# A change to a kernel

A Trainium2 kernel in Tile. Each change is traced through the code before it is run; then its result is given, and at the end why.

## The inputs

From the reference program:

~~~python
D_MODEL = 1024
BATCH = 1
SEQ = 1024
DEPTH = 2
N_MIXERS = 2
EPS = 1e-6
ATTN_HEADS = 16
ATTN_KV_HEADS = 4
ATTN_HEAD_DIM = D_MODEL // ATTN_HEADS
ATTN_GROUP = ATTN_HEADS // ATTN_KV_HEADS
WINDOW = 128
BLOCK = 128
ROPE_THETA = 500000.0
ROPE_DIM = ATTN_HEAD_DIM // 4
Q_W = ATTN_HEADS * ATTN_HEAD_DIM
KV_W = ATTN_KV_HEADS * ATTN_HEAD_DIM
MEM_LEN = 256
MEM_HEADS = 4
MEM_HEAD_DIM = 128
MEM_W = MEM_HEADS * MEM_HEAD_DIM
LRU_WIDTH = D_MODEL
LRU_BLOCKS = 8
LRU_BLOCK_DIM = LRU_WIDTH // LRU_BLOCKS
LRU_C = 8.0
CONV_WIDTH = 4
CONV_LEFT = (CONV_WIDTH - 1) // 2
ATTN_IN_W = Q_W + 2 * KV_W + MEM_W
LRU_IN_W = 2 * LRU_WIDTH + MEM_W
MIX_OUT_W = Q_W + MEM_W
D_FF = 4 * D_MODEL
NEG = -1e30
DEPTH_2 = 1
HEAD_DIM = 64
SB_HEADS = 8
SW_HEADS = 8
SW_KV_HEADS = 2
SB_WIDTH = SB_HEADS * HEAD_DIM
SW_WIDTH = SW_HEADS * HEAD_DIM
SW_KV_WIDTH = SW_KV_HEADS * HEAD_DIM
MIX_WIDTH = SB_WIDTH + SW_WIDTH
RMS_EPS = 1e-6
NEG_INF = -1e30
_drawn_inputs = setup_inputs
def setup_inputs(seed=0):
    out = dict(first_inputs(seed))
    for name, value in second_inputs(seed + 1).items():
        if name != "x":
            out[name + "_2"] = value
    return out
def setup_inputs(seed=0):
    import zlib
    import numpy as np
    out = dict(_drawn_inputs(seed))
    spreads = {}
    factors = {'mem_norm': 8.0,
     'attn_sinks': 8.0,
     'lru_ba': 8.0,
     'lru_bx': 8.0,
     'b_ada_2': 8.0,
     'norm_g_2': 8.0,
     'sinks_2': 64.0,
     'final_g_2': 27.767}
    for name, (base, spread) in spreads.items():
        noise = np.random.default_rng([zlib.crc32(name.encode()), seed]).standard_normal(out[name].shape)
        drawn = base * np.exp(spread * noise) if base else spread * noise
        out[name] = __import__('jax').numpy.asarray(drawn.astype(out[name].dtype))
    for name, factor in factors.items():
        out[name] = (out[name] * factor).astype(out[name].dtype)
    return out
~~~

## The kernel

This version passes the check below. Parts that the changes do not touch are left out, as marked.

~~~python
import math
from contextlib import ExitStack, nullcontext
import numpy as np
import concourse.bass as bass
import concourse.tile as tile
from concourse import mybir
from concourse.masks import make_identity
from concourse._compat import with_exitstack
F32 = mybir.dt.float32
F32R = mybir.dt.float32r
BF16 = mybir.dt.bfloat16
I32 = mybir.dt.int32
AF = mybir.ActivationFunctionType
ALU = mybir.AluOpType
AX = mybir.AxisListType
PSUM = bass.MemoryType.PSUM
DRAM = bass.MemoryType.DRAM
P = 128
D = 1024
S = 1024
KC = D // P
NB = S // P
HT = 512
ML = 256
EPS = 1e-6
NEG = -1e30
HD = 64
TWO_PI_A = 6.28125
TWO_PI_B = float(np.float32(1.93500518798828125e-3))
TWO_PI_C = float(2 * math.pi - TWO_PI_A - TWO_PI_B)
MAGIC = 12582912.0
VEC = {}
# ... lines 33 to 37 left out
NVEC = _o
@with_exitstack
def net_kernel(ctx: ExitStack, tc: tile.TileContext, xT, memT, vecs, pos, sinks, invf, mask0, maskc, alibi,
               w_memk, w_memv, w_attn, w_mq, w_out, w_up, w_down, w_lru, w_gate, w_in2, w_out2, w_ada, outT):
    nc = tc.nc
    pe, act, dve, pool = nc.tensor, nc.scalar, nc.vector, nc.gpsimd
    cp = ctx.enter_context(tc.tile_pool(name="cp", bufs=1))
    wp = ctx.enter_context(tc.tile_pool(name="wp", bufs=1))
    dp = ctx.enter_context(tc.tile_pool(name="dp", bufs=1, space=DRAM))
    hp = ctx.enter_context(tc.tile_pool(name="hp", bufs=1, side="right"))
    class Tags:
        def __init__(self, pool_, bufs):
            self.pool, self.bufs = pool_, bufs
        def tile(self, shape, dt, tag, name):
            return self.pool.tile(shape, dt, tag=tag, name=name, bufs=self.bufs.get(tag, 2))
    n_name = [0]
    psp = Tags(ctx.enter_context(tc.tile_pool(name="ps", bufs=1, space=PSUM)), {"mm": 2, "S": 3, "tr": 2, "po": 1})
    turn = [0]
    def bank(base):
        tag = ("mm", "S", "tr", "mm", "S", "tr", "S")[turn[0] % 7]
        turn[0] += 1
        return psp.tile([P, 512], F32, tag, nm(base))
    def gate_bank(base):
        tag = ("S", "tr", "S", "tr", "S")[turn[0] % 5]
        turn[0] += 1
        return psp.tile([P, 512], F32, tag, nm(base))
    def nm(base):
        n_name[0] += 1
        return f"{base}_{n_name[0]}"
    ident = cp.tile([P, P], F32, tag="ident", name="ident")
    make_identity(nc, ident)
    ones = cp.tile([P, P], F32, tag="ones", name="ones")
    dve.memset(ones, 1.0)
    vec = cp.tile([P, NVEC], F32, tag="vec", name="vec")
    nc.scalar.dma_start(vec, vecs)
    def ahead(n):
        return tc.high_priority(offset=n) if n else nullcontext()
    def V(key, i):
        return vec[:, VEC[key] + i:VEC[key] + i + 1]
    def split(hi, lo, src, hi_eng=None):
        if hi_eng is dve:
            dve.tensor_copy(hi, src)
        else:
            act.copy(hi, src)
        dve.tensor_tensor(out=lo, in0=src, in1=hi.bitcast(F32), op=ALU.subtract)
    def weight(src, n=1024, hi_eng=None):
        raw = wp.tile([P, 1024], F32, tag="wr", name=nm("wr"), bufs=3)
        nc.sync.dma_start(raw[:, :n], src)
        hi = wp.tile([P, 1024], F32R, tag="wh", name=nm("wh"), bufs=4)
        lo = wp.tile([P, 1024], F32R, tag="wl", name=nm("wl"), bufs=4)
        split(hi[:, :n], lo[:, :n], raw[:, :n], hi_eng)
        return hi, lo
    def mm3(out, terms, start=True, stop=True):
        n = len(terms)
        for i, (lh, ll, rh, rl) in enumerate(terms):
            pe.matmul(out, lh, rh, start=start and i == 0, stop=False)
            pe.matmul(out, lh, rl, start=False, stop=False)
            pe.matmul(out, ll, rh, start=False, stop=stop and i == n - 1)
    def hs(th):
        return slice(th * HT, th * HT + HT)
    class Sums:
        def __init__(self, tmp, n=HT):
            self.tmp, self.n, self.acc = tmp, n, None
        def add(self, c, src):
            n = self.n
            if self.acc is None:
                self.acc = self.tmp.tile([P, HT], F32, tag="ac", name=nm("acc"))
                act.activation(self.acc[:, :n], src, AF.Square)
                return
            sq = self.tmp.tile([P, HT], F32, tag="sq", name=nm("sq"))
            act.activation(sq[:, :n], src, AF.Square)
            e = dve if c == KC - 1 else pool
            e.tensor_tensor(out=self.acc[:, :n], in0=self.acc[:, :n], in1=sq[:, :n], op=ALU.add)
        def total(self, psp):
            ps = psp.tile([P, 512], F32, tag="po", name=nm("psn"))
            for j in range(self.n // P):
                pe.matmul(ps[:, 2 * j:2 * j + 1], self.acc[:, j * P:j * P + P], ones[:, 0:1], start=True, stop=True)
            return ps
    class Sums2:
        def __init__(self, tmp, psp, g2):
            self.tmp, self.n, self.psp, self.g2, self.ps = tmp, HT, psp, g2, None
        def add(self, c, src):
            if self.ps is None:
                self.ps = self.psp.tile([P, 512], F32, tag="po", name=nm("psn"))
            sq = self.tmp.tile([P, HT], F32, tag="sq", name=nm("sq"))
            act.activation(sq, src, AF.Square)
            for j in range(4):
                pe.matmul(self.ps[:, 2 * j:2 * j + 2], sq[:, j * P:j * P + P], self.g2[:, c, :],
                          start=c == 0 and j == 0, stop=c == KC - 1, skip_group_check=True)
        def total(self, psp):
            return self.ps
    def rstd(out, var, t, r0):
        act.activation(t, var, AF.Sqrt)
        dve.reciprocal(r0, t)
        dve.tensor_tensor(out=t, in0=r0, in1=r0, op=ALU.mult)
        dve.tensor_tensor(out=t, in0=t, in1=var, op=ALU.mult)
        dve.tensor_scalar(out=t, in0=t, scalar1=-0.5, scalar2=1.5, op0=ALU.mult, op1=ALU.add)
        dve.tensor_tensor(out=out, in0=r0, in1=t, op=ALU.mult)
    def spread(r, n, tmp, psp):
        dg = tmp.tile([P, 512], F32, tag="sq", name=nm("dg"))
        for j in range(n // P):
            dve.tensor_scalar(out=dg[:, j * P:j * P + P], in0=ident, scalar1=r[:, j:j + 1], scalar2=None, op0=ALU.mult)
        pr = psp.tile([P, 512], F32, tag="po", name=nm("psr"))
        pe.matmul(pr[:, :n], ones, dg[:, :n], start=True, stop=True)
        return pr
    def norm_r(sums, tmp, psp, rtile, first=False, rtile2=None, keep=None):
        n = sums.n
        nt = n // P
        ps = sums.total(psp)[:, :2 * nt].rearrange("p (j a) -> p j a", a=2)
        st = cp.tile([P, 6, 4], F32, tag="nst", name=nm("nst"), bufs=2)
# ... lines 148 to 162 left out
    def h_tiles():
        hh = [hp.tile([P, S], F32R, tag=f"hh{c}", name=nm("hh")) for c in range(KC)]
        hl = [hp.tile([P, S], F32R, tag=f"hl{c}", name=nm("hl")) for c in range(KC)]
        return hh, hl
    def norm_h(x, hh, hl, th, sums, tmp, rp, psp, gain, shift=None, first=False):
        r = rp.tile([P, HT], F32, tag="R", name=nm("R"))
# ... lines 169 to 172 left out
        else:
            r1 = tmp.tile([P, HT], F32, tag="ru", name=nm("R1"))
            norm_r(sums, tmp, psp, r1, True, r)
        for c in range(KC):
            hr = tmp.tile([P, HT], F32, tag="hr", name=nm("hr"))
# ... lines 178 to 189 left out
    mixh = [dp.tile([P, 12, S], F32R, tag=f"mixh{l}", name=f"mixh{l}") for l in range(3)]
    mixl = [dp.tile([P, 12, S], F32R, tag=f"mixl{l}", name=f"mixl{l}") for l in range(3)]
    mkh_d = [dp.tile([P, 4, ML], F32R, tag=f"mkh{l}", name=f"mkhd{l}") for l in range(2)]
    mkl_d = [dp.tile([P, 4, ML], F32R, tag=f"mkl{l}", name=f"mkld{l}") for l in range(2)]
    mv_d = [dp.tile([P, 2, 512], F32, tag=f"mv{l}", name=f"mvd{l}") for l in range(2)]
    x_d = [dp.tile([P, KC, S], F32, tag=f"xd{l}", name=f"xd{l}") for l in range(2)]
    def down_groups(x, order, load_u, pieces, up, psp, sums, after_half):
        for gi, g in enumerate(order):
            us = load_u(gi, g)
# ... lines 199 to 225 left out
    def add_x(x, c, th, ps):
        xs = x[c][:, hs(th)]
        dve.tensor_tensor(out=xs, in0=xs, in1=ps, op=ALU.add)
    def mix_loader(l, upool):
        def load(gi, g):
            us = []
            for k in range(4):
                if gi < 2:
                    uh = hp.tile([P, S], F32R, tag=f"hh{4 * gi + k}", name=nm("uh"))
                    ul = hp.tile([P, S], F32R, tag=f"hl{4 * gi + k}", name=nm("ul"))
                else:
                    uh = upool.tile([P, S], F32R, tag="uh", name=nm("uh"))
                    ul = upool.tile([P, S], F32R, tag="ul", name=nm("ul"))
                nc.sync.dma_start(uh.bitcast(F32), mixh[l][:, g * 4 + k, :].bitcast(F32))
                nc.sync.dma_start(ul.bitcast(F32), mixl[l][:, g * 4 + k, :].bitcast(F32))
                us.append((uh, ul))
            return us
        return load
    def mem_units(l, hh, hl, pieces, tp, psp, order, qtag=("mqh", "mql")):
        sc = 1.0 / math.sqrt(128.0)
        heads = {}
        def part_a(h, th):
            if h not in heads:
                wh, wl = weight(pieces[h])
                mkh = tp.tile([P, ML], F32R, tag="mkh", name=nm("mkh"))
                mkl = tp.tile([P, ML], F32R, tag="mkl", name=nm("mkl"))
                mv = tp.tile([P, 2, P], F32, tag="mv", name=nm("mv"))
                nc.sync.dma_start(mkh.bitcast(F32), mkh_d[l][:, h, :].bitcast(F32))
                nc.sync.dma_start(mkl.bitcast(F32), mkl_d[l][:, h, :].bitcast(F32))
                nc.sync.dma_start(mv, mv_d[l][:, :, h * P:h * P + P])
                heads[h] = (wh, wl, mkh, mkl, mv)
            wh, wl, mkh, mkl, mv = heads[h]
            ps = psp.tile([P, HT], F32, tag="mm", name=nm("psq"))
            mm3(ps, [(wh[:, k * P:k * P + P], wl[:, k * P:k * P + P], hh[k][:, hs(th)], hl[k][:, hs(th)])
                     for k in range(KC)])
            qh = tp.tile([P, HT], F32R, tag=qtag[0], name=nm("mqh"))
            ql = tp.tile([P, HT], F32R, tag=qtag[1], name=nm("mql"))
            split(qh, ql, ps)
            mx = tp.tile([P, 4], F32, tag="st", name=nm("mx"))
            p = tp.tile([P, 4, ML], F32, tag="mP", name=nm("mp"))
            sm = tp.tile([P, 4], F32, tag="st", name=nm("sm"))
            for u in range(2):
                s2 = psp.tile([P, 2, ML], F32, tag="S", name=nm("ms"))
                for j in range(2):
                    t = 2 * u + j
                    mm3(s2[:, j, :], [(qh[:, t * P:t * P + P], ql[:, t * P:t * P + P], mkh, mkl)])
                mxu = mx[:, 2 * u:2 * u + 2]
                dve.reduce_max(mxu, s2, axis=AX.X)
                dve.tensor_scalar(out=mxu, in0=mxu, scalar1=-sc, scalar2=None, op0=ALU.mult)
                for j in range(2):
                    t = 2 * u + j
                    act.activation(p[:, t, :], s2[:, j, :], AF.Exp, bias=mx[:, t:t + 1], scale=sc,
                                   accum_out=sm[:, t:t + 1])
            dve.reciprocal(sm, sm)
            for t in range(4):
                dve.tensor_scalar(out=p[:, t, :], in0=p[:, t, :], scalar1=sm[:, t:t + 1], scalar2=None, op0=ALU.mult)
            return p, mv
        def part_b(h, th, p, mv):
            pts = []
            for m in range(2):
                pt = psp.tile([P, 512], F32, tag="tr", name=nm("mtr"))
                for t in range(4):
                    pe.transpose(pt[:, t * P:t * P + P], p[:, t, m * P:m * P + P], ident)
                pts_ = tp.tile([P, 512], F32, tag="pt", name=nm("mpt"))
                if m == 0:
                    act.copy(pts_, pt)
                else:
                    dve.tensor_copy(pts_, pt)
                pts.append(pts_)
            po = psp.tile([P, HT], F32, tag="po", name=nm("mo"))
            for m in range(2):
                pe.matmul(po, mv[:, m, :], pts[m], start=m == 0, stop=m == 1)
            oh = tp.tile([P, HT], F32R, tag="stgh", name=nm("moh"))
            ol = tp.tile([P, HT], F32R, tag="stgl", name=nm("mol"))
            split(oh, ol, po)
            nc.sync.dma_start(mixh[l][:, 8 + h, hs(th)].bitcast(F32), oh.bitcast(F32))
            nc.sync.dma_start(mixl[l][:, 8 + h, hs(th)].bitcast(F32), ol.bitcast(F32))
        return [(lambda h=h, th=th: part_a(h, th), lambda r, h=h, th=th: part_b(h, th, *r)) for h, th in order]
    sk = cp.tile([P, 32], F32, tag="sk", name="sk")
    nc.scalar.dma_start(sk, sinks)
    nsk = cp.tile([P, 32], F32, tag="nsk", name="nsk")
    dve.tensor_scalar(out=nsk, in0=sk, scalar1=-1.0, scalar2=None, op0=ALU.mult)
    def sink_softmax(tp, pst, p, ks, nk):
        nmx = tp.tile([P, 4], F32, tag="st", name=nm("nmx"))
        dve.scalar_tensor_tensor(out=nmx, in0=pst, scalar=-1.0, in1=ks[0], op0=ALU.mult, op1=ALU.min)
        es = tp.tile([P, 4], F32, tag="st", name=nm("es"))
        dve.tensor_tensor(out=es, in0=ks[1], in1=nmx, op=ALU.add)
        act.activation(es, es, AF.Exp)
        sm = tp.tile([P, 4], F32, tag="st", name=nm("sm"))
# ... lines 315 to 326 left out
    hh, hl = h_tiles()
    with tc.tile_pool(name="s0", bufs=1) as tp, \
            tc.tile_pool(name="s0t", bufs=2) as tk, tc.tile_pool(name="s0r", bufs=2) as rp:
        tk = Tags(tk, {"sq": 3, "hr": 2})
        mem = tp.tile([P, KC, ML], F32, tag="mem", name="mem")
        for q in range(4):
            (nc.sync if q % 2 else nc.scalar).dma_start(mem[:, 2 * q:2 * q + 2, :], memT[:, 2 * q:2 * q + 2, :])
        xs = [tp.tile([P, S], F32, tag=f"x{c}", name=f"xs{c}") for c in range(KC)]
        memh = tp.tile([P, KC, ML], F32R, tag="memh", name="memh")
        meml = tp.tile([P, KC, ML], F32R, tag="meml", name="meml")
# ... lines 337 to 343 left out
        rm = rp.tile([P, ML], F32, tag="Rm", name="rmem")
        rcol = tp.tile([P, 2], F32, tag="rcol", name="rcol")
        norm_r(msum, tk, psp, rm, keep=rcol)
        for l in range(2):
            mkh = tp.tile([P, 4, ML], F32R, tag="mkh", name=nm("mkh"))
            mkl = tp.tile([P, 4, ML], F32R, tag="mkl", name=nm("mkl"))
            for h in range(4):
# ... lines 351 to 357 left out
                mk = tk.tile([P, ML], F32, tag="mk", name=nm("mk"))
# ... lines 359 to 362 left out
            mv = tp.tile([P, 2, 512], F32, tag="mv", name=nm("mv"))
# ... lines 364 to 377 left out
    C16 = cp.tile([P, NB, 16], F32, tag="C16", name="C16")
    S16 = cp.tile([P, NB, 16], F32, tag="S16", name="S16")
    posi = cp.tile([P, NB], I32, tag="posi", name="posi")
    nc.gpsimd.dma_start(posi, pos)
    invs = cp.tile([P, 8], F32, tag="invs", name="invs")
    nc.gpsimd.dma_start(invs, invf)
    posf = cp.tile([P, NB], F32, tag="posf", name="posf")
    dve.tensor_copy(posf, posi)
    ang = cp.tile([P, NB, 8], F32, tag="ang", name="ang")
    kk = cp.tile([P, NB, 8], F32, tag="kk", name="kk")
    tg = cp.tile([P, NB, 8], F32, tag="tg", name="tg")
# ... lines 389 to 402 left out
    msk = cp.tile([P, 384], F32, tag="msk", name="msk")
    nc.gpsimd.dma_start(msk, mask0)
    with tc.tile_pool(name="a0", bufs=1, reuse_waits="tile") as tp_:
        T = Tags(tp_, {"q": 12, "st": 12, "pt": 4, "mP": 1})
        gs = {}
        def proj_a(g, t):
            if g not in gs:
                gs[g] = ([weight(w_attn[g * 4 + q], 768) for q in range(4)],
                         T.tile([P, 2, S], F32R, "ks", nm("ks")), T.tile([P, NB, HD], F32, "vr", nm("vr")), [])
            ws, ks, vr, qs = gs[g]
            ps = psp.tile([P, 512], F32, tag="mm", name=nm("psp"))
# ... lines 414 to 416 left out
            row = T.tile([P, 384], F32, "row", nm("row"))
# ... lines 418 to 422 left out
            ta = T.tile([P, 5, 16], F32, "ta", nm("ta"))
            tb = T.tile([P, 5, 16], F32, "tb", nm("tb"))
# ... lines 425 to 429 left out
            rs = T.tile([P, 6, 2, HD], F32R, "rs", nm("rs"))
# ... lines 431 to 437 left out
        def proj_b(g, t, rs):
            ws, ks, vr, qs = gs[g]
            pq = psp.tile([P, 512], F32, tag="tr", name=nm("pq"))
            for j in range(4):
                pe.transpose(pq[:, j * P:j * P + P], rs[:, j, :, :].rearrange("p a d -> p (a d)").bitcast(F32), ident)
            qt = T.tile([P, 4, P], F32R, "q", nm("qt"))
            act.copy(qt.rearrange("p j t -> p (j t)"), pq)
            pk = psp.tile([P, 512], F32, tag="tr", name=nm("pk"))
            for j in range(2):
                pe.transpose(pk[:, j * P:j * P + P], rs[:, 4 + j, :, :].rearrange("p a d -> p (a d)").bitcast(F32), ident)
            dve.tensor_copy(ks[:, :, t * P:t * P + P], pk[:, :256].rearrange("p (a t) -> p a t", a=2))
            qs.append(qt)
        def attn_a(g, n):
# ... lines 451 to 454 left out
            p = T.tile([P, 4, 384], F32, "P", nm("p"))
            mx = T.tile([P, 4], F32, "st", nm("mx"))
            for i in range(4):
                s1 = psp.tile([P, 512], F32, tag="S", name=nm("s1"))
# ... lines 459 to 466 left out
        def attn_b(g, n, p):
# ... lines 468 to 470 left out
            for b in range(k1 - k0):
                pt = psp.tile([P, 512], F32, tag="tr", name=nm("ptr"))
                for i in range(4):
                    pe.transpose(pt[:, i * P:i * P + P], p[:, i, b * P:b * P + P], ident)
                pb = T.tile([P, 512], F32, "pt", nm("pb"))
# ... lines 476 to 480 left out
            po = psp.tile([P, 512], F32, tag="po", name=nm("po"))
# ... lines 482 to 485 left out
            if n % 2 == 0:
                stg[0] = T.tile([P, 2, 256], F32R, "stgh", nm("sth"))
                stg[1] = T.tile([P, 2, 256], F32R, "stgl", nm("stl"))
# ... lines 489 to 501 left out
        mus = mem_units(0, hh, hl, w_mq[0:4], T, psp, [(i // 2, i % 2) for i in range(8)], ("q", "q"))
        units = [(g, n) for g in range(4) for n in range(NB)]
        nxt = attn_a(0, 0)
# ... lines 505 to 520 left out
    def load_x(x, src):
        for c in range(KC):
            nc.sync.dma_start(x[c], src[:, c, :])
    def mlp(l, x, hh, hl, upool, tk, psp, extra, sums, after_half):
        def make_u(gi, g):
            us, ws = [], []
            for f in range(4):
                us.append((upool.tile([P, S], F32R, tag="uh", name=nm("uh")),
                           upool.tile([P, S], F32R, tag="ul", name=nm("ul"))))
                ws.append(None)
            loop = [(f, th) for th in range(2) for f in range(4)] if gi == 0 else [(f, th) for f in range(4) for th in range(2)]
            for f, th in loop:
                with ahead(60 if gi == 0 and th == 0 else 0):
# ... lines 534 to 539 left out
                    r = tk.tile([P, 512], F32, tag="ru", name=nm("r"))
                    act.activation(r, ps, AF.Relu)
                    u = tk.tile([P, 512], F32, tag="ru", name=nm("u"))
# ... lines 543 to 547 left out
    cond = cp.tile([P, 8], F32, tag="cond", name="cond")
    mod = cp.tile([P, 24], F32, tag="mod", name="mod")
    gain2 = cp.tile([P, 8], F32, tag="gain2", name="gain2")
    fin2 = cp.tile([P, KC, 2], F32, tag="fin2", name="fin2")
# ... lines 552 to 555 left out
    for l in range(2):
        if l == 1:
            sp8 = cp.tile([P, 16], F32, tag="sp8", name="sp8")
            nsp8 = cp.tile([P, 16], F32, tag="nsp8", name="nsp8")
            lam = vec[:, VEC["lam"]:VEC["lam"] + 16]
            la = cp.tile([P, 16], F32, tag="la", name="la")
            lz = cp.tile([P, 16], F32, tag="lz", name="lz")
            lw = cp.tile([P, 16], F32, tag="lw", name="lw")
# ... lines 564 to 579 left out
            with tc.tile_pool(name="a1", bufs=1, reuse_waits="tile") as tp_:
                T = Tags(tp_, {"xch": 1, "xcl": 1, "sq": 1, "i": 3, "r": 3})
                for tag in ("gl", "r", "i", "a", "sq"):
                    T.tile([P, S], F32, tag, nm("rsv"))
                def lru_p(cs):
                    res, ws = [], {}
                    for c in cs:
                        xb = T.tile([P, S + 4], F32, "xb", nm("xb"))
                        pool.memset(xb[:, 0:1], 0.0)
                        pool.memset(xb[:, S + 1:S + 3], 0.0)
                        res.append((xb, T.tile([P, S], F32, "gl", nm("gl"))))
                    work = [(i, what) for i in range(len(cs)) for what in range(2)]
                    if len(cs) > 1:
                        loop = [(w, th) for th in range(2) for w in work]
                    else:
                        loop = [(w, th) for w in work for th in range(2)]
                    for w, th in loop:
                        i, what = w
                        with ahead(60 if len(cs) > 1 and th == 0 else 0):
                            if w not in ws:
                                ws[w] = weight(w_lru[what * 8 + cs[i]], hi_eng=dve)
                            wh, wl = ws[w]
                            ps = psp.tile([P, HT], F32, tag="mm", name=nm("psx"))
                            mm3(ps, [(wh[:, k * P:k * P + P], wl[:, k * P:k * P + P], hh[k][:, hs(th)], hl[k][:, hs(th)])
                                     for k in range(KC)])
                            xb, gl = res[i]
                            act.copy(gl[:, hs(th)] if what else xb[:, 1 + th * HT:1 + th * HT + HT], ps)
                    return res
                def lru_c(c, xb):
                    xc = T.tile([P, S], F32, "xc", nm("xc"))
                    dve.tensor_scalar(out=xc, in0=xb[:, 0:S], scalar1=V("convw", c), scalar2=V("convb", c),
                                      op0=ALU.mult, op1=ALU.add)
                    for tap in range(1, 4):
                        dve.scalar_tensor_tensor(out=xc, in0=xb[:, tap:tap + S], scalar=V("convw", 8 * tap + c),
                                                 in1=xc, op0=ALU.mult, op1=ALU.add)
                    xch = T.tile([P, S], F32R, "xch", nm("xch"))
                    xcl = T.tile([P, S], F32R, "xcl", nm("xcl"))
                    split(xch, xcl, xc)
                    return xc, xch, xcl
                def lru_g(c, xch, xcl):
                    wh, wl = weight(w_gate[c], 512, hi_eng=dve)
                    res = []
                    for d in range(2):
                        r = T.tile([P, S], F32, "r", nm("r"))
                        ii = T.tile([P, S], F32, "i", nm("i"))
# ... lines 625 to 632 left out
                def lru_e(c, xc, gl, ri):
                    av = []
                    for d in range(2):
                        r, ii = ri[d]
                        a = T.tile([P, S], F32, "a", nm("a"))
                        act.activation(a, r, AF.Exp, scale=nsp8[:, 8 * d + c:8 * d + c + 1])
                        act.activation(r, r, AF.Tanh, scale=sp8[:, 8 * d + c:8 * d + c + 1])
                        sq = T.tile([P, S], F32, "sq", nm("sq"))
                        pool.tensor_tensor(out=sq, in0=a, in1=a, op=ALU.mult)
                        dve.scalar_tensor_tensor(out=r, in0=sq, scalar=1.0, in1=r, op0=ALU.add, op1=ALU.mult)
                        pool.tensor_tensor(out=ii, in0=ii, in1=xc, op=ALU.mult)
                        av.append(a)
                    for d in range(2):
                        act.activation(ri[d][0], ri[d][0], AF.Sqrt)
                    act.activation(gl, gl, AF.Gelu_apprx_tanh)
                    for d in range(2):
                        r, ii = ri[d]
                        a = av[d]
                        dve.tensor_tensor(out=ii, in0=ii, in1=r, op=ALU.mult)
                        if d == 0:
                            dve.tensor_tensor_scan(out=r, data0=a, data1=ii, initial=0.0, op0=ALU.mult, op1=ALU.add)
                        else:
                            dve.tensor_tensor_scan(out=r[:, ::-1], data0=a[:, ::-1], data1=ii[:, ::-1], initial=0.0,
                                                   op0=ALU.mult, op1=ALU.add)
                    y = ri[0][1]
                    pool.tensor_tensor(out=y, in0=ri[0][0], in1=ri[1][0], op=ALU.add)
                    dve.tensor_tensor(out=y, in0=y, in1=gl, op=ALU.mult)
                    for th in range(2):
                        yh = T.tile([P, HT], F32R, "stgh", nm("yh"))
                        yl = T.tile([P, HT], F32R, "stgl", nm("yl"))
                        split(yh, yl, y[:, hs(th)])
                        nc.sync.dma_start(mixh[1][:, c, hs(th)].bitcast(F32), yh.bitcast(F32))
                        nc.sync.dma_start(mixl[1][:, c, hs(th)].bitcast(F32), yl.bitcast(F32))
                pn = lru_p((0, 1))
                cn = lru_c(0, pn[0][0])
                for c in range(KC):
                    gl, cc = pn.pop(0)[1], cn
                    if 0 < c < KC - 1:
                        pn += lru_p((c + 1,))
                    ri = lru_g(c, cc[1], cc[2])
                    if c + 1 < KC:
                        cn = lru_c(c + 1, pn[0][0])
                    lru_e(c, cc[0], gl, ri)
        with ExitStack() as ph:
            up = ph.enter_context(tc.tile_pool(name=f"u{l}", bufs=5, reuse_waits="tile"))
            order = (0, 1, 2)
            loader = mix_loader(l, up)
            first_u = None
            if l == 1:
                with tc.tile_pool(name="am", bufs=1, reuse_waits="tile") as tp_:
                    T = Tags(tp_, {"st": 8, "pt": 4, "mkh": 2, "mkl": 2, "mv": 2})
                    mus = mem_units(1, hh, hl, w_mq[4:8], T, psp, [(i // 2, i % 2) for i in range(8)])
                    nxt = mus[0][0]()
                    for i in range(8):
                        cur = nxt
                        if i < 7:
                            nxt = mus[i + 1][0]()
                        if i == 4:
                            first_u = loader(2, 0)
                        mus[i][1](cur)
            xp = ph.enter_context(tc.tile_pool(name=f"x{l}", bufs=1, reuse_waits="tile"))
            tk = Tags(ph.enter_context(tc.tile_pool(name=f"t{l}", bufs=1, reuse_waits="tile")),
                      {"ac": 1, "sq": 3, "hr": 2, "ru": 2})
            rp = ph.enter_context(tc.tile_pool(name=f"r{l}", bufs=1, reuse_waits="tile"))
            x = [xp.tile([P, S], F32, tag=f"x{c}", name=nm("x")) for c in range(KC)]
# ... lines 698 to 700 left out
            def load_mix(gi, g):
                if l == 0:
                    us = loader(gi, g)
                else:
                    us = first_u if gi == 0 else loader(gi - 1, g)
                if gi == 0:
                    load_x(x, xT if l == 0 else x_d[0])
                return us
            def mid(th):
                if th == 0:
                    nh.append(h_tiles())
                norm_h(x, *nh[-1], th, msums[th], tk, rp, psp, lambda c: V("mlpn", 8 * l + c))
            down_groups(x, order, load_mix, w_out[l * 12:l * 12 + 12], add_x, psp, msums, mid)
            def modulation(q):
                if l or q >= 6:
# ... lines 716 to 719 left out
                acc = tk.tile([P, 512], F32, tag="hr", name=nm("acm"))
                for k2 in range(4):
                    raw = wp.tile([P, 1024], F32, tag="wr", name=nm("wra"), bufs=3)
# ... lines 723 to 730 left out
                psa = psp.tile([P, HT], F32, tag="po", name=nm("psa"))
# ... lines 732 to 740 left out
            def end(th):
# ... lines 742 to 748 left out
                r1s.append(norm_h(x, *nh[-1], th, esums[th], tk, rp, psp, lambda c: gain2[:, c:c + 1],
                                  lambda c: mod[:, c:c + 1], True))
                if th == 1:
                    for h2 in range(2):
                        for c in range(KC):
# ... lines 754 to 756 left out
                            nc.sync.dma_start(x_d[l][:, c, hs(h2)], xs_)
            mlp(l, x, *nh[0], up, tk, psp, modulation, esums, end)
            hh, hl = nh[-1]
    identb = cp.tile([P, P], BF16, tag="identb", name="identb")
    dve.tensor_copy(identb, ident)
    mskc = cp.tile([P, P], BF16, tag="mskc", name="mskc")
    mskf = cp.tile([P, P], F32, tag="mskf", name="mskf")
    nc.gpsimd.dma_start(mskf, maskc)
    dve.tensor_copy(mskc, mskf)
    with tc.tile_pool(name="a2", bufs=1, reuse_waits="tile") as tp_:
        T = Tags(tp_, {"qkh": 4, "qkl": 4, "be": 4, "st": 8, "wt": 3})
        def proj(w, th):
            wh, wl = w
            ps = psp.tile([P, HT], F32, tag="mm", name=nm("pj"))
            mm3(ps, [(wh[:, k * P:k * P + P], wl[:, k * P:k * P + P], hh[k][:, hs(th)], hl[k][:, hs(th)])
                     for k in range(KC)])
            return ps
        class Piece:
            def __init__(self, piece, kind):
                self.piece, self.kind, self.w = piece, kind, None
            def start(self):
                self.w = weight(w_in2[self.piece])
                if self.kind == "split":
                    self.t = (T.tile([P, S], F32R, "qkh", nm("qkh")), T.tile([P, S], F32R, "qkl", nm("qkl")))
                elif self.kind == "rows":
                    self.t = T.tile([P, NB, P], F32, "vr", nm("vr"))
                else:
                    self.t = T.tile([P, S], F32, "sg", nm("sg"))
            def half(self, th):
                if self.w is None:
                    self.start()
                ps = proj(self.w, th)
                if self.kind == "split":
                    split(self.t[0][:, hs(th)], self.t[1][:, hs(th)], ps)
                elif self.kind == "rows":
                    vt = T.tile([P, HT], F32, "wt", nm("vt"))
                    act.copy(vt, ps)
                    pt = psp.tile([P, 512], F32, tag="tr", name=nm("vtr"))
                    for t in range(4):
                        pe.transpose(pt[:, t * P:t * P + P], vt[:, t * P:t * P + P], ident)
                    dve.tensor_copy(self.t[:, 4 * th:4 * th + 4, :].rearrange("p t d -> p (t d)"), pt)
                else:
                    sg = self.t[:, hs(th)]
                    act.activation(sg, ps, AF.Sigmoid)
                    dve.tensor_tensor(out=sg, in0=sg, in1=ps, op=ALU.mult)
        def stage_out(st, po, sg, chunk, n0, w):
            o0 = (n0 * P) % HT
            if o0 == 0:
                st[0] = T.tile([P, HT], F32R, "stgh", nm("sh"))
                st[1] = T.tile([P, HT], F32R, "stgl", nm("sl"))
            y = T.tile([P, 256], F32, "y", nm("y"))
            dve.tensor_tensor(out=y[:, :w], in0=sg[:, n0 * P:n0 * P + w], in1=po[:, :w], op=ALU.mult)
            split(st[0][:, o0:o0 + w], st[1][:, o0:o0 + w], y[:, :w])
            if o0 + w == HT:
                th = (n0 * P) // HT
                nc.sync.dma_start(mixh[2][:, chunk, hs(th)].bitcast(F32), st[0].bitcast(F32))
                nc.sync.dma_start(mixl[2][:, chunk, hs(th)].bitcast(F32), st[1].bitcast(F32))
        def sb_a(pc, n, j):
            (qh, ql), (kh, kl) = pc[0].t, pc[1].t
            nk = (n + 1) * P
            rs_ = slice(64 * j, 64 * j + 64)
            qs_ = slice(n * P, n * P + P)
            be = T.tile([P, S], F32, "be", nm("be"))
            om = T.tile([P, S + 1], F32, "om", nm("om"))
            pool.memset(om[:, nk:nk + 1], 1.0)
            for k0 in range(0, nk, 512):
                w = min(512, nk - k0)
                diag = k0 + w == nk
                z = psp.tile([P, 512], F32, tag="S", name=nm("z"))
                zz = z[:, :w]
                pe.matmul(zz, qh[rs_, qs_], kh[rs_, k0:k0 + w], start=True, stop=False)
                pe.matmul(zz, qh[rs_, qs_], kl[rs_, k0:k0 + w], start=False, stop=False)
                pe.matmul(zz, ql[rs_, qs_], kh[rs_, k0:k0 + w], start=False, stop=not diag)
                if diag:
                    pe.matmul(z[:, w - P:w], identb, mskc, start=False, stop=True)
                act.activation(om[:, k0:k0 + w], zz, AF.Sigmoid, scale=-0.125)
                act.activation(be[:, k0:k0 + w], zz, AF.Sigmoid, scale=0.125)
            dve.tensor_tensor_scan(out=om[:, :nk][:, ::-1], data0=om[:, :nk][:, ::-1],
                                   data1=om[:, :nk][:, ::-1], initial=1.0, op0=ALU.mult, op1=ALU.bypass)
            e = pool if j else dve
            e.tensor_tensor(out=be[:, :nk], in0=be[:, :nk], in1=om[:, 1:nk + 1], op=ALU.mult)
            return be
        def sb_b(pc, n, bes, st, chunk):
            vr, sg = pc[2].t, pc[3].t
            po = psp.tile([P, HT], F32, tag="po", name=nm("po"))
            for j in range(2):
                rs_ = slice(64 * j, 64 * j + 64)
                be = bes[j]
                for k0 in range(0, n + 1, 4):
                    kn = min(4, n + 1 - k0)
                    pt = psp.tile([P, 512], F32, tag="tr", name=nm("wtr"))
                    for b in range(kn):
                        pe.transpose(pt[:, b * P:b * P + P], be[:, (k0 + b) * P:(k0 + b + 1) * P], ident)
                    wt = T.tile([P, 512], F32, "wt", nm("wt"))
                    if k0 == 0:
                        dve.tensor_copy(wt[:, :kn * P], pt[:, :kn * P])
                    else:
                        act.copy(wt[:, :kn * P], pt[:, :kn * P])
                    for b in range(kn):
                        pe.matmul(po[rs_, :P], vr[:, k0 + b, rs_], wt[:, b * P:b * P + P],
                                  start=k0 + b == 0, stop=k0 + b == n, skip_group_check=True)
            stage_out(st, po, sg, chunk, n, P)
        def sw_a(pk, pq, c, n0, alb):
            (kh, kl), (qh, ql) = pk.t, pq.t
            p = T.tile([P, 4, 256], F32, "be", nm("wp"))
            mx = T.tile([P, 4], F32, "st", nm("wmx"))
            nks = []
            for nn in range(2):
                s2 = psp.tile([P, 2, 256], F32, tag="S", name=nm("ws"))
# ... lines 866 to 882 left out
        def sw_b(pv, pg, c, n0, p, st):
            vr, sg = pv.t, pg.t
            po = psp.tile([P, HT], F32, tag="po", name=nm("wpo"))
            for nn in range(2):
# ... lines 887 to 889 left out
                pt = psp.tile([P, 512], F32, tag="tr", name=nm("swt"))
                for j in range(2):
                    for b in range(kb):
                        o = (j * kb + b) * P
                        pe.transpose(pt[:, o:o + P], p[:, 2 * nn + j, b * P:b * P + P], ident)
                wt = T.tile([P, 512], F32, "wt", nm("swp"))
                (act.copy if nn else dve.tensor_copy)(wt[:, :2 * kb * P], pt[:, :2 * kb * P])
                for j in range(2):
                    rs_ = slice(64 * j, 64 * j + 64)
                    for b in range(kb):
                        o = (j * kb + b) * P
                        pe.matmul(po[rs_, nn * P:nn * P + P], vr[:, k0 + b, rs_], wt[:, o:o + P],
                                  start=b == 0, stop=b == kb - 1, skip_group_check=True)
            stage_out(st, po, sg, 4 + c, n0, 256)
        KINDS = ("split", "split", "rows", "gate")
        pairs = [[Piece(4 * p + i, KINDS[i]) for i in range(4)] for p in range(4)]
        swk, swv = Piece(16, "split"), Piece(17, "rows")
        swq = [Piece(18 + 2 * c, "split") for c in range(4)]
        swg = [Piece(19 + 2 * c, "gate") for c in range(4)]
        for th in range(2):
            for i in range(4):
                with ahead(0 if th else 120):
                    pairs[0][i].half(th)
        fill = [[(pc, th) for pc in pairs[p + 1] for th in range(2)] for p in range(3)]
        fill.append([(pc, th) for pc in (swk, swv, swq[0], swg[0]) for th in range(2)])
        for p in range(4):
            st = [None, None]
            nxt = [sb_a(pairs[p], 0, j) for j in range(2)]
            for n in range(NB):
                cur = nxt
                if n + 1 < NB:
                    nxt = [sb_a(pairs[p], n + 1, j) for j in range(2)]
                pc, th = fill[p][n]
                pc.half(th)
                sb_b(pairs[p], n, cur, st, p)
        for c in range(4):
            st = [None, None]
            alb = T.tile([P, 2, 256], F32, "alb", nm("alb"))
            nc.gpsimd.dma_start(alb, alibi[:, 2 * c:2 * c + 2, :])
            nxt = sw_a(swk, swq[c], c, 0, alb)
            for n0 in range(0, NB, 2):
                cur = nxt
                if n0 + 2 < NB:
                    nxt = sw_a(swk, swq[c], c, n0 + 2, alb)
                if c < 3:
                    (swq[c + 1] if n0 < 4 else swg[c + 1]).half((n0 // 2) % 2)
                sw_b(swv, swg[c], c, n0, cur, st)
    with tc.tile_pool(name="x2", bufs=1, reuse_waits="tile") as xp, \
            tc.tile_pool(name="t2", bufs=2, reuse_waits="tile") as tk, \
            tc.tile_pool(name="r2", bufs=2, reuse_waits="tile") as rp:
        x = [xp.tile([P, S], F32, tag=f"x{c}", name=nm("x")) for c in range(KC)]
        loader = mix_loader(2, None)
        def load_last(gi, g):
            us = loader(gi, g)
            if gi == 0:
                load_x(x, x_d[1])
            return us
        def add_gated(x, c, th, ps):
            xs = x[c][:, hs(th)]
            dve.scalar_tensor_tensor(out=xs, in0=ps, scalar=mod[:, 16 + c:17 + c], in1=xs, op0=ALU.mult, op1=ALU.add)
        sums = [Sums(tk) for _ in range(2)]
        def finish(th):
            r = rp.tile([P, HT], F32, tag="R", name=nm("R"))
            norm_r(sums[th], tk, psp, r)
            for c in range(KC):
                xs_ = x[c][:, hs(th)]
                if c % 3 == 2:
                    pool.tensor_tensor(out=xs_, in0=xs_, in1=r, op=ALU.mult)
                    act.activation(xs_, xs_, AF.Copy, scale=V("fg", c))
                else:
                    dve.scalar_tensor_tensor(out=xs_, in0=xs_, scalar=V("fg", c), in1=r, op0=ALU.mult, op1=ALU.mult)
                (nc.sync if c % 2 else nc.scalar).dma_start(outT[:, c, hs(th)], xs_)
        down_groups(x, range(2), load_last, w_out2, add_gated, psp, sums, finish)
def _kc_cols(w):
    k, n = w.shape
    return w.reshape(k // P, P, n // P, P).transpose(2, 1, 0, 3).reshape(n // P, P, k)
def _down(w):
    k, n = w.shape
    return w.reshape(k // 512, 4, P, 4, 256).transpose(0, 3, 2, 1, 4).reshape(k // 512 * 4, P, 1024)
def _feat(a, last):
    return a.reshape(-1, last // P, P).transpose(2, 0, 1).reshape(P, -1)
# ... lines 971 to 983 left out
    half = 8
# ... lines 985 to 1008 left out
    wl = a["lru_w_in"][0]
# ... lines 1010 to 1039 left out
ORDER = ("xT", "memT", "vecs", "pos", "sinks", "invf", "mask0", "maskc", "alibi", "w_memk", "w_memv", "w_attn", "w_mq",
         "w_out", "w_up", "w_down", "w_lru", "w_gate", "w_in2", "w_out2", "w_ada")
def kernel(**inputs):
# ... lines 1043 to 1047 left out
    for name in ORDER:
        arr = packed[name]
        arrays[f"in_{name}"] = arr
        args.append(nc.dram_tensor(f"in_{name}", arr.shape, mybir.dt.from_np(arr.dtype), kind="ExternalInput").ap())
    args.append(nc.dram_tensor("out_T", (P, KC, S), F32, kind="ExternalOutput").ap())
# ... lines 1053 to 1058 left out
~~~

## The check

Each version is built for the chip and then run in the instruction-level simulator with its race detector on. The run must end, and the outputs must be finite and agree with the reference within bounds. A version can fail by a data race, a semaphore race, a deadlock, NaN or inf, wrong values, a read of memory that it has not written, or a refusal by the build. The simulator fills memory that was never written with NaN and refuses most reads of bytes that still belong to an earlier tile. Tile gives a tile its slot at its first write; tiles of one tag take their slots in the order in which the code first writes them, while other ready work may be reordered; a deadlock over slots is found when the kernel is built.

## Change 1, to the kernel above

~~~diff
--- before.py
+++ after.py
@@ -49,7 +49,10 @@
         def __init__(self, pool_, bufs):
             self.pool, self.bufs = pool_, bufs
         def tile(self, shape, dt, tag, name):
-            return self.pool.tile(shape, dt, tag=tag, name=name, bufs=self.bufs.get(tag, 2))
+            pl = self.pool
+            if isinstance(pl, dict):
+                pl = pl.get(tag, pl[None])
+            return pl.tile(shape, dt, tag=tag, name=name, bufs=self.bufs.get(tag, 2))
     n_name = [0]
     psp = Tags(ctx.enter_context(tc.tile_pool(name="ps", bufs=1, space=PSUM)), {"mm": 2, "S": 3, "tr": 2, "po": 1})
     turn = [0]
@@ -244,7 +247,7 @@
     def mem_units(l, hh, hl, pieces, tp, psp, order, qtag=("mqh", "mql")):
         sc = 1.0 / math.sqrt(128.0)
         heads = {}
-        def part_a(h, th):
+        def part_p(h, th):
             if h not in heads:
                 wh, wl = weight(pieces[h])
                 mkh = tp.tile([P, ML], F32R, tag="mkh", name=nm("mkh"))
@@ -261,6 +264,9 @@
             qh = tp.tile([P, HT], F32R, tag=qtag[0], name=nm("mqh"))
             ql = tp.tile([P, HT], F32R, tag=qtag[1], name=nm("mql"))
             split(qh, ql, ps)
+            return qh, ql
+        def part_s(h, th, qh, ql):
+            wh, wl, mkh, mkl, mv = heads[h]
             mx = tp.tile([P, 4], F32, tag="st", name=nm("mx"))
             p = tp.tile([P, 4, ML], F32, tag="mP", name=nm("mp"))
             sm = tp.tile([P, 4], F32, tag="st", name=nm("sm"))
@@ -280,6 +286,8 @@
             for t in range(4):
                 dve.tensor_scalar(out=p[:, t, :], in0=p[:, t, :], scalar1=sm[:, t:t + 1], scalar2=None, op0=ALU.mult)
             return p, mv
+        def part_a(h, th):
+            return part_s(h, th, *part_p(h, th))
         def part_b(h, th, p, mv):
             pts = []
             for m in range(2):
@@ -300,7 +308,8 @@
             split(oh, ol, po)
             nc.sync.dma_start(mixh[l][:, 8 + h, hs(th)].bitcast(F32), oh.bitcast(F32))
             nc.sync.dma_start(mixl[l][:, 8 + h, hs(th)].bitcast(F32), ol.bitcast(F32))
-        return [(lambda h=h, th=th: part_a(h, th), lambda r, h=h, th=th: part_b(h, th, *r)) for h, th in order]
+        return [(lambda h=h, th=th: part_a(h, th), lambda r, h=h, th=th: part_b(h, th, *r),
+                 lambda h=h, th=th: part_p(h, th), lambda r, h=h, th=th: part_s(h, th, *r)) for h, th in order]
     sk = cp.tile([P, 32], F32, tag="sk", name="sk")
     nc.scalar.dma_start(sk, sinks)
     nsk = cp.tile([P, 32], F32, tag="nsk", name="nsk")
@@ -577,10 +586,12 @@
             dve.scalar_tensor_tensor(out=sp8, in0=sp8, scalar=2.0, in1=la, op0=ALU.mult, op1=ALU.add)
             dve.tensor_scalar(out=sp8, in0=sp8, scalar1=8.0, scalar2=None, op0=ALU.mult)
             dve.tensor_scalar(out=nsp8, in0=sp8, scalar1=-1.0, scalar2=None, op0=ALU.mult)
-            with tc.tile_pool(name="a1", bufs=1, reuse_waits="tile") as tp_:
-                T = Tags(tp_, {"xch": 1, "xcl": 1, "sq": 1, "i": 3, "r": 3})
-                for tag in ("gl", "r", "i", "a", "sq"):
-                    T.tile([P, S], F32, tag, nm("rsv"))
+            def side_pool(st, name, side):
+                return st.enter_context(tc.tile_pool(name=name, bufs=1, side=side, reuse_waits="tile"))
+            with ExitStack() as ph:
+                ra, rb, le = side_pool(ph, "a1r", "right"), side_pool(ph, "a1q", "right"), side_pool(ph, "a1", "left")
+                T = Tags({"xb": ra, "xc": ra, "xch": ra, "xcl": ra, "gl": rb, "stgh": rb, None: le},
+                         {"xch": 1, "xcl": 1, "sq": 1, "i": 3, "r": 3})
                 def lru_p(cs):
                     res, ws = [], {}
                     for c in cs:
@@ -673,23 +684,24 @@
                     if c + 1 < KC:
                         cn = lru_c(c + 1, pn[0][0])
                     lru_e(c, cc[0], gl, ri)
+        if l == 1:
+            with ExitStack() as ph:
+                mq, le = side_pool(ph, "amq", "right"), side_pool(ph, "am", "left")
+                T = Tags({"mqh": mq, "mql": mq, None: le}, {"st": 12, "pt": 4, "mqh": 6, "mql": 6})
+                mus = mem_units(1, hh, hl, w_mq[4:8], T, psp, [(i // 2, i % 2) for i in range(8)])
+                pq = [mus[i][2]() for i in range(6)]
+                nxt = mus[0][3](pq[0])
+                for i in range(8):
+                    cur = nxt
+                    if i < 2:
+                        pq.append(mus[6 + i][2]())
+                    if i < 7:
+                        nxt = mus[i + 1][3](pq[i + 1])
+                    mus[i][1](cur)
         with ExitStack() as ph:
-            up = ph.enter_context(tc.tile_pool(name=f"u{l}", bufs=5, reuse_waits="tile"))
             order = (0, 1, 2)
+            up = ph.enter_context(tc.tile_pool(name=f"u{l}", bufs=5, side="right", reuse_waits="tile"))
             loader = mix_loader(l, up)
-            first_u = None
-            if l == 1:
-                with tc.tile_pool(name="am", bufs=1, reuse_waits="tile") as tp_:
-                    T = Tags(tp_, {"st": 8, "pt": 4, "mkh": 2, "mkl": 2, "mv": 2})
-                    mus = mem_units(1, hh, hl, w_mq[4:8], T, psp, [(i // 2, i % 2) for i in range(8)])
-                    nxt = mus[0][0]()
-                    for i in range(8):
-                        cur = nxt
-                        if i < 7:
-                            nxt = mus[i + 1][0]()
-                        if i == 4:
-                            first_u = loader(2, 0)
-                        mus[i][1](cur)
             xp = ph.enter_context(tc.tile_pool(name=f"x{l}", bufs=1, reuse_waits="tile"))
             tk = Tags(ph.enter_context(tc.tile_pool(name=f"t{l}", bufs=1, reuse_waits="tile")),
                       {"ac": 1, "sq": 3, "hr": 2, "ru": 2})
@@ -699,10 +711,7 @@
             msums = [Sums(tk) for _ in range(2)]
             esums = [Sums2(tk, psp, fin2) if l else Sums(tk) for _ in range(2)]
             def load_mix(gi, g):
-                if l == 0:
-                    us = loader(gi, g)
-                else:
-                    us = first_u if gi == 0 else loader(gi - 1, g)
+                us = loader(gi, g)
                 if gi == 0:
                     load_x(x, xT if l == 0 else x_d[0])
                 return us
@@ -763,8 +772,10 @@
     mskf = cp.tile([P, P], F32, tag="mskf", name="mskf")
     nc.gpsimd.dma_start(mskf, maskc)
     dve.tensor_copy(mskc, mskf)
-    with tc.tile_pool(name="a2", bufs=1, reuse_waits="tile") as tp_:
-        T = Tags(tp_, {"qkh": 4, "qkl": 4, "be": 4, "st": 8, "wt": 3})
+    with ExitStack() as ph:
+        ri = ph.enter_context(tc.tile_pool(name="a2r", bufs=1, side="right", reuse_waits="tile"))
+        le = ph.enter_context(tc.tile_pool(name="a2", bufs=1, reuse_waits="tile"))
+        T = Tags({"qkh": ri, "qkl": ri, "vr": ri, None: le}, {"qkh": 4, "qkl": 4, "be": 4, "st": 8, "wt": 3})
         def proj(w, th):
             wh, wl = w
             ps = psp.tile([P, HT], F32, tag="mm", name=nm("pj"))
@@ -906,12 +917,20 @@
         swk, swv = Piece(16, "split"), Piece(17, "rows")
         swq = [Piece(18 + 2 * c, "split") for c in range(4)]
         swg = [Piece(19 + 2 * c, "gate") for c in range(4)]
+        early = [pairs[0][0], pairs[0][1], pairs[1][0], pairs[1][1]]
         for th in range(2):
-            for i in range(4):
+            for pc in early:
                 with ahead(0 if th else 120):
-                    pairs[0][i].half(th)
-        fill = [[(pc, th) for pc in pairs[p + 1] for th in range(2)] for p in range(3)]
-        fill.append([(pc, th) for pc in (swk, swv, swq[0], swg[0]) for th in range(2)])
+                    pc.half(th)
+        for pc in pairs[0][2:]:
+            for th in range(2):
+                pc.half(th)
+        rest = [pairs[1][2], pairs[1][3], pairs[2][0], pairs[2][1], pairs[2][2], pairs[2][3]] + pairs[3]
+        rest += [swk, swv, swq[0], swg[0]]
+        rest = [(pc, th) for pc in rest for th in range(2)]
+        fill = [rest[8 * p:8 * p + 8] for p in range(4)]
+        for p in range(4):
+            fill[p] += [None] * (NB - len(fill[p]))
         for p in range(4):
             st = [None, None]
             nxt = [sb_a(pairs[p], 0, j) for j in range(2)]
@@ -919,8 +938,9 @@
                 cur = nxt
                 if n + 1 < NB:
                     nxt = [sb_a(pairs[p], n + 1, j) for j in range(2)]
-                pc, th = fill[p][n]
-                pc.half(th)
+                if fill[p][n]:
+                    pc, th = fill[p][n]
+                    pc.half(th)
                 sb_b(pairs[p], n, cur, st, p)
         for c in range(4):
             st = [None, None]
~~~

### Trace

1. Hunks in order.
 - `Tags.tile`: picks a pool by tag when given a dict.
 - `mem_units`: `part_a` split into `part_p` (weights, `mkh/mkl/mv`, `mm` bank, q tiles) and `part_s` (scores, tags `S`, `st`, `mP`). The unit tuple grows to four.
 - LRU pools: `a1r`, `a1q` (right) and `a1` (left); the reserving loop is gone.
 - Layer 1 memory units: moved before the `u` pool, with six q tiles ahead, `mqh/mql` bufs 6, `mkh/mkl/mv` at the default 2.
 - `u{l}`: right side; `first_u` gone; `load_mix` calls `loader(gi, g)`.
 - `a2`: `qkh/qkl/vr` in right pool `a2r`, the rest left; counts unchanged.
 - Projection schedule: `early`, `rest`, `fill` rebuilt; `None` entries guarded.

2. `Tags.tile`: for dict pools `pl.get(tag, pl[None])`. Each dict given has a `None` key. A tag keeps one pool throughout, and `bufs.get(tag, 2)` is unchanged. PSUM still passes a plain pool. Closed.

3. Layer 0 memory units: that loop is left out in part, but indices 0 and 1 of the tuple still hold `part_a` and `part_b`, and `part_a` runs the same statements in the same order. `part_s` refetches `wh, wl, mkh, mkl, mv` from `heads[h]`, filled by `part_p`. Closed.

4. Layer 1 memory units: does running six `part_p` ahead lock the slots? `pq` covers i=0..5, heads 0,0,1,1,2,2. The third `mkh` (head 2) needs head 0's slot, released by `part_s` of units 0 and 1. Those read q tiles 0 and 1 and head 0 data, nothing of head 2. The third `mv` needs the reads in `part_b` of units 0 and 1, which likewise use head 0 only. Unit 6's q tile is the seventh on six slots and needs `part_s(pq[0])`, written before it. Unit 7's needs `part_s(pq[1])`, issued at i=0, and its write comes at i=1. Head 3's `mkh` needs head 1's slot, free after `part_s` of units 2 and 3; neither needs head 3. The `mm` banks are drained by `split` into q slots that free in that order. No cycle here.

5. Memory-output loads: the old `loader(2, 0)` used `upool` because `hh/hl` were still in use. Now `loader(0, 0)` takes tags `hh0..hh3`, `hl0..hl3`. Their last old readers are the `part_p` matmuls, written earlier, so the slots free. This is the path `l == 0` used, with `order` 0, 1, 2. The reads come from `mixh[1]`, chunks 0 to 11, written by `lru_e` and `part_b`. Closed.

6. LRU pools: the same tiles of the same sizes, now over three pools; the removed `T.tile` calls had no writes. Staging `stgh` is in `rb` and `stgl` falls to `le`. No tile is read under another name. Space: `a1` contents do not grow. The `am` set grows by q tiles, 4 more each of 2 KiB for `mqh` and `mql`, 16 KiB, while `u1` (5 slots × 2 tags × 4 KiB = 40 KiB) no longer coexists with it. Closed.

7. The new `a2` schedule. `rest` as pieces:
 - 0..3: `[1][2] [1][3] [2][0] [2][1]`
 - 4..7: `[2][2] [2][3] [3][0] [3][1]`
 - 8..11: `[3][2] [3][3] swk swv`
 - 12..13: `swq0 swg0`
 Each piece has two halves, so 28 entries. `fill[0..2]` hold 8 each, `fill[3]` holds 4 plus four `None`. All pieces are projected before use: pair 1's `vr` and gate in p=0, pair 3's in p=2 at n=0..3.

8. `qkh/qkl`, 4 slots: `early` fills all four with pairs 0 and 1. At p=0, n=4, `pairs[2][0]` is the fifth. Does it lock? It needs `pairs[0][0]` released, whose last reader is `sb_a(pairs[0], 7, j)`, written at n=6. Until then its two halves hold both `mm` banks. `sb_a` uses `S`, `be`, `om`; `sb_b` uses `po`, `tr`, `wt`, `y`, `stgh`, `stgl`. None is held by a `split` piece, and other ready work may be reordered, so `sb_a` 6 and 7 go ahead and the slot frees. The same holds for `[3][0]` at p=1 and `swk` at p=2. A delay, no cycle.

9. `vr`, default 2 slots, order of first writes: `[0][2]`, `[1][2]`, `[2][2]`, `[3][2]`, `swv`.
 - `[1][2]` at p=0, n=0: second slot.
 - `[2][2]` at p=1, n=0: slot of `[0][2]`, whose last read is `sb_b(pairs[0], 7)`, earlier. Fine.
 - `[3][2]` at p=2, n=0: slot of `[1][2]`, free after p=1. Fine.
 - `swv` at p=2, n=6 and 7: the slots hold `[2][2]` and `[3][2]`. `[3][2]` is needed in p=3. `[2][2]` is read through `vr = pc[2].t` in `sb_b(pairs[2], 6)` and `sb_b(pairs[2], 7)`, both written after the `half` of their own n.

10. Can reordering rescue this as in step 8? A `rows` half does more than hold `mm`: `act.copy(vt, ps)`, then `pt = psp.tile(... tag="tr")`, four `pe.transpose`, then `dve.tensor_copy(self.t[...], pt)`. The `tr` tag has 2 banks.
 - n=6: `swv.half(0)` fills one `tr` bank; its copy to `swv.t` waits for the `vr` slot. `sb_b(pairs[2], 6)` cycles its four `tr` tiles (2 heads × k0=0,4) through the other bank.
 - n=7: `swv.half(1)` takes that second bank; its copy goes into the same unplaced `swv.t`.
 - `sb_b(pairs[2], 7)` needs a `tr` bank for its first `pe.transpose(pt...)`. Tiles of one tag are first written in code order, so it cannot overtake `half(1)`.
 The ring: `tr` bank ← copy into `swv.t` ← `vr` slot of `[2][2]` ← matmuls of `sb_b(pairs[2], 7)` ← `tr` bank.

11. Is there an escape in the counts? `bufs` has no `vr`, so 2 stands; `"tr": 2` is unchanged. `vt` needs only a `wt` slot and is ready. In the old schedule `swv` came at p=3, n=2 and 3, after `sb_b(pairs[2], 7)`, so the ring did not exist. No escape is found.

12. Gates: `sg` has 2 slots; `[1][3]` is in p=0, `[2][3]` in p=1, `[3][3]` in p=2, `swg0` in p=3 at n=2. Each takes a slot whose readers ended in an earlier p. Closed.

13. Weighing: the pool moves and the split of `part_a` close. The `qkh` early writes only delay. The `swv` halves at p=2 hold both `tr` banks while waiting on a reader that needs one, on every schedule that keeps tag order. The forecast is a slot deadlock found when the kernel is built.

Verdict before the run: it deadlocks (chance of passing: 4 in 100).

### Result

The version deadlocked.

~~~text
DeadlockException: Deadlock detected!
Tile alb_4021_22877 (needed by I-22878, InstDMACopy from kernel.py::948) is waiting for a slot of tag 'alb' of pool 'a2' (bufs=2); all of that tag's slots are held by alb_3881_22115, alb_3951_22496.
Tile uh_4156_23535 (needed by I-23537, InstDMACopy from kernel.py::242) is waiting for a slot of tag 'hh0' of pool 'hp' (bufs=1); all of that tag's slots are held by hh_3172_18430.
Tile ul_4157_23536 (needed by I-23538, InstDMACopy from kernel.py::243) is waiting for a slot of tag 'hl0' of pool 'hp' (bufs=1); all of that tag's slots are held by hl_3180_18438.
Tile uh_4158_23539 (needed by I-23541, InstDMACopy from kernel.py::242) is waiting for a slot of tag 'hh1' of pool 'hp' (bufs=1); all of that tag's slots are held by hh_3173_18431.
Tile ul_4159_23540 (needed by I-23542, InstDMACopy from kernel.py::243) is waiting for a slot of tag 'hl1' of pool 'hp' (bufs=1); all of that tag's slots are held by hl_3181_18439.
Tile vr_3717_21325 (needed by I-21358, InstTensorCopy from kernel.py::808) is waiting for a slot of tag 'vr' of pool 'a2r' (bufs=2); all of that tag's slots are held by vr_3448_20007, vr_3602_20769.
Tile be_3750_21512 (needed by I-21521, InstActivation from kernel.py::844) is waiting for a slot of tag 'be' of pool 'a2' (bufs=4); all of that tag's slots are held by be_3706_21283, be_3710_21301, be_3744_21488, be_3747_21500.
Tile wtr_3735_21438 (needed by I-21439, InstMatmult from kernel.py::860) is waiting for a slot of tag 'tr' of pool 'ps' (bufs=2); all of that tag's slots are held by vtr_3720_21353, vtr_3733_21431.
Tile om_3771_21589 (needed by I-21590, InstMemset from kernel.py::832) is waiting for a slot of tag 'om' of pool 'a2' (bufs=2); all of that tag's slots are held by om_3751_21513, om_3754_21525.
Tile z_3775_21603 (needed by I-21604, InstMatmult from kernel.py::838) is waiting for a slot of tag 'S' of pool 'ps' (bufs=3); all of that tag's slots are held by z_3752_21515, z_3755_21527, z_3772_21591.
[cut]
~~~

## Trying a fix

Step 10's ring stands: vr_3717 (`swv`, line 808) waits on vr_3448 and vr_3602; wtr_3735 (line 860) waits on vtr_3720 and vtr_3733. `swv` must follow `sb_b(pairs[2], 7)`. Swapping it with `swq[0]` in `rest` supplies that without another 4 KiB `vr` slot. The message is cut.

~~~diff
--- before.py
+++ after.py
@@ -927,5 +927,5 @@
                 pc.half(th)
         rest = [pairs[1][2], pairs[1][3], pairs[2][0], pairs[2][1], pairs[2][2], pairs[2][3]] + pairs[3]
-        rest += [swk, swv, swq[0], swg[0]]
+        rest += [swk, swq[0], swv, swg[0]]
         rest = [(pc, th) for pc in rest for th in range(2)]
         fill = [rest[8 * p:8 * p + 8] for p in range(4)]
~~~

`swv` now falls at p=3, n=0 and 1, after every reader of `[2][2]`. `swq[0]` moves to p=2, n=6 and 7; it needs the slot of `[2][1]`, whose last reader `sb_a(pairs[2], 7, j)` is written before it and needs no `mm` bank, as with `[3][1]` at p=1. `swg[0]` keeps its place and no tile grows. The remaining risk is a space, race or value fault elsewhere that the deadlock hid. Chance of passing: 88 in 100.

The patched version passed the check.

The run confirms that moving `swv` behind p=2 is enough: the build orders every instruction and the outputs agree, though the patched version was not run on a chip. The patch cures the fault by the order of two entries alone. The try's "`swv` must follow `sb_b(pairs[2], 7)`" asks for more than this ring needs: with only `swv.half(1)` behind it, `half(0)` would hold one `tr` bank and leave the other to that reader. It gives up only the earlier place of `swv`; `swq[0]` takes it, and the rest of the change stays. The run kept `vr` at two slots, so it did not test a third slot or the space for one.

## Why change 1 failed

Rule: tiles of one tag are first written in code order, as the stated check says, and a slot frees only when its tile's readers are done. A projection that waits for a slot must therefore not hold every bank of a tag that the slot's last reader still needs. Before the change, `fill.append(...)` put `swk, swv, swq[0], swg[0]` wholly in p=3, behind all readers of pair 2, and that protected these lines.

On a chip. The build stops while the instructions are being ordered, so no program exists and nothing reaches a chip.

The trace in hindsight. Steps 9 and 10 decided it: step 9 by placing `swv` against the slots of pairs 2 and 3, step 10 by adding the two `tr` banks.

Step 12 is false in one case: "Each takes a slot whose readers ended in an earlier p". `[1][3]`, at p=0, n=2, is only the second `sg` tile and takes the unused slot; the other three fit, and nothing turns on it.

Recounted and right: 28 entries in step 7, 16 KiB and 40 KiB in step 6. The patched version keeps the pool moves and the `part_p` split, which settles the doubts of steps 4 to 6 for this check. It also keeps the early `qkh` writes of step 8, which close no ring. Step 3 rests partly on the left-out layer 0 loop.

To carry over. When projections are moved earlier in a software pipeline, find for each tile the last reader of the slot it will take, and check that neither this reader nor anything it waits for needs a later slot, in PSUM or SBUF, of a tag whose slots are all held by work that waits for this reader.
